# A change to a kernel

A Trainium2 kernel in raw Bass. Each change is traced through the code before it is run; then its result is given, and at the end why.

## The inputs

From the reference program:

~~~python
D_MODEL = 1024
BATCH = 1
SEQ = 512
DEPTH = 1
DEC_BATCH = 8
DEC_SEQ = 8
PAST_LEN = 4096
PAGE_SIZE = 128
N_HEADS = 8
HEAD_DIM = 64
D_ATTN = N_HEADS * HEAD_DIM
D_CV = D_MODEL // 2
D_MIX = D_ATTN + D_CV
D_IN = 3 * D_ATTN + 2 * D_CV
MOBA_BLOCK = 256
MOBA_TOPK = 3
CV_WIDTH = 31
D_FF = 2816
FFN_CONV_WIDTH = 3
Q_CHUNK = 16
RMS_EPS = 1e-6
LN_EPS = 1e-5
kernel_name = 'hymba_moba_conformer_convffn_step'
_drawn_inputs = setup_inputs
def setup_inputs(seed: int = 0) -> dict:
    key = jax.random.key(seed)
    ks = jax.random.split(key, 24)
    f32 = jnp.float32
    n_pages = PAST_LEN // PAGE_SIZE
    n_phys = (DEC_BATCH * n_pages * 5 + 3) // 4
    def nrm(k, shape, s):
        return jax.random.normal(k, shape, f32) * s
    def gain(k, shape):
        return 1.0 + 0.02 * jax.random.normal(k, shape, f32)
    perm = jax.random.permutation(ks[2], n_phys)
    page_table = perm[:DEC_BATCH * n_pages].reshape(DEC_BATCH, n_pages).astype(jnp.int32)
    return {
        'x_prompt': nrm(ks[0], (BATCH, SEQ, D_MODEL), 1.0),
        'x_sample': nrm(ks[1], (DEC_BATCH, DEC_SEQ, D_MODEL), 1.0),
        'cache_k': nrm(ks[3], (DEPTH, n_phys, PAGE_SIZE, N_HEADS, HEAD_DIM), 1.0),
        'cache_v': nrm(ks[4], (DEPTH, n_phys, PAGE_SIZE, N_HEADS, HEAD_DIM), 1.0),
        'page_table': page_table,
        'state_cv': nrm(ks[5], (DEPTH, DEC_BATCH, CV_WIDTH - 1, D_CV), 0.5),
        'state_ffn': nrm(ks[6], (DEPTH, DEC_BATCH, FFN_CONV_WIDTH - 1, 2 * D_FF), 1.0),
        'g_pre_mix': gain(ks[7], (DEPTH, D_MODEL)),
        'w_in': nrm(ks[8], (DEPTH, D_MODEL, D_IN), D_MODEL ** -0.5),
        'b_in': nrm(ks[9], (DEPTH, D_IN), 0.02),
        'w_cv_dw': nrm(ks[10], (DEPTH, CV_WIDTH, D_CV), CV_WIDTH ** -0.5),
        'b_cv_dw': nrm(ks[11], (DEPTH, D_CV), 0.02),
        'g_cv_ln': gain(ks[12], (DEPTH, D_CV)),
        'b_cv_ln': nrm(ks[13], (DEPTH, D_CV), 0.02),
        'w_cv_pw': nrm(ks[14], (DEPTH, D_CV, D_CV), D_CV ** -0.5),
        'b_cv_pw': nrm(ks[15], (DEPTH, D_CV), 0.02),
        'w_out': nrm(ks[16], (DEPTH, D_MIX, D_MODEL), D_MIX ** -0.5),
        'g_post_mix': gain(ks[17], (DEPTH, D_MODEL)),
        'g_pre_ffn': gain(ks[18], (DEPTH, D_MODEL)),
        'w_up': nrm(ks[19], (DEPTH, D_MODEL, 2 * D_FF), D_MODEL ** -0.5),
        'w_ffn_dw': nrm(ks[20], (DEPTH, FFN_CONV_WIDTH, 2 * D_FF), FFN_CONV_WIDTH ** -0.5),
        'b_ffn_dw': nrm(ks[21], (DEPTH, 2 * D_FF), 0.02),
        'w_down': nrm(ks[22], (DEPTH, D_FF, D_MODEL), D_FF ** -0.5),
        'g_post_ffn': gain(ks[23], (DEPTH, D_MODEL)),
    }
def setup_inputs(seed=0):
    import zlib
    import numpy as np
    out = dict(_drawn_inputs(seed))
    spreads = {}
    factors = {'g_pre_mix': 2.697,
     'g_cv_ln': 3.085,
     'b_cv_ln': 3.387,
     'g_post_mix': 3.481,
     'g_pre_ffn': 2.876,
     'b_ffn_dw': 3.319,
     'g_post_ffn': 17.818,
     'b_cv_pw': 5.526}
    for name, (base, spread) in spreads.items():
        noise = np.random.default_rng([zlib.crc32(name.encode()), seed]).standard_normal(out[name].shape)
        drawn = base * np.exp(spread * noise) if base else spread * noise
        out[name] = __import__('jax').numpy.asarray(drawn.astype(out[name].dtype))
    for name, factor in factors.items():
        out[name] = (out[name] * factor).astype(out[name].dtype)
    return out
~~~

## The kernel

This version passes the check below. Parts that the changes do not touch are left out, as marked.

~~~python
from contextlib import ExitStack
import concourse.bass as bass
from concourse import mybir
ALU = mybir.AluOpType
ACT = mybir.ActivationFunctionType
AX = mybir.AxisListType
F32 = mybir.dt.float32
F32R = mybir.dt.float32r
I32 = mybir.dt.int32
BF16 = mybir.dt.bfloat16
P = 128
D = 1024
KC = D // P
TP_ = 512
NB, NT = 8, 8
TS = NB * NT
TOK = TP_ + TS
HALF = TOK // 2
TT = 5
H, DH = 8, 64
HP = H // 2
# ... lines 22 to 30 left out
DFF = 2816
FT_N = DFF // P
UXS = 2 + NT
UXW = 2 + TP_ + NB * UXS
# ... lines 35 to 48 left out
def tok(t):
    return P if t < 4 else TS
class Steps:
    def __init__(self, eng, sem, base=0):
        self.eng, self.sem, self.base, self.n = eng, sem, base, 0
    def then(self, ins):
        self.n += 1
        ins.then_inc(self.sem, 1)
        self.eng.wait_ge(self.sem, self.base + self.n)
def build_layer(nc, a):
    ctx = ExitStack()
    with ctx:
# ... lines 61 to 70 left out
        hT_ = sb("hT", [P, KC * TOK])
        base["A"] = nc.sbuf_base
        A = sb("A", [P, 19064])
        base["B"] = nc.sbuf_base
        B = sb("B", [P, 30720])
        def rounded(name, mem, off, *dims):
            start = base["hT" if mem is hT_ else "A" if mem is A else "B"]
            return nc.alloc_sbuf_tensor_at(name, [P, *dims], F32R, offset=start + 4 * off)
# ... lines 79 to 81 left out
        def at(mem, off, *dims):
            n = 1
            for d in dims:
                n *= d
            v = mem[:, off:off + n]
            if len(dims) == 2:
                return v.rearrange("p (a b) -> p a b", a=dims[0])
            if len(dims) == 3:
                return v.rearrange("p (a b c) -> p a b c", a=dims[0], b=dims[1])
            if len(dims) == 4:
                return v.rearrange("p (a b c d) -> p a b c d", a=dims[0], b=dims[1], c=dims[2])
            return v
# ... lines 94 to 100 left out
        dwv = cst("dw").rearrange("p (u f j) -> p u f j", u=2, f=FT_N)
        hT = hT_[:, :].rearrange("p (k t) -> p k t", k=KC)
        mixT = hT
        qZ = at(A, 0, HP, 2, TP_)
        kP = at(A, 4096, HP, TP_)
        vP = at(A, 6144, TT, DA)
        glu = at(A, 8704, CT, GLUW)
        conv = at(A, 12088, CT, TOK)
        oT = at(A, 14392, NB, P)
        qR = at(A, 15416, 2 * H, TS)
        qS = at(A, 16440, 2 * H, 32)
        kTs = at(A, 16952, HP, TS)
        kOwn = at(A, 17208, 2 * H, TS)
        sig = at(A, 18232, TOK)
        qTs = at(A, 18232, HP, TS)
        kN = at(B, 0, 4, 4, DA)
        kT = at(B, 8192, 4, 2 * H, P)
        vN = at(B, 16384, 4, 4, DA)
        wz = at(B, 24576, KC, 2, P)
        S = at(B, 26624, 2, 1024)
        pT = at(B, 28672, 2, SUPER, P)
        rank = at(B, 28672, 2 * BLK * BLK)
        rankv = rank.rearrange("p (g n m) -> p g n m", g=2, n=BLK)
        vT = at(B, 28672, TP_)
        xA = at(B, 8192, TT, D)
        junkA = at(B, 13312, D)
        histN = at(B, 14336, 2, DA)
        bvB = at(B, 15360, DA)
        wq = at(B, 16384, KC, DA)
        wv = wq
        wk = at(B, 26624, KC, DA)
        pP = at(B, 0, 2, 4, TP_)
        pPT = at(B, 4096, 2, 4, TP_)
# ... lines 134 to 140 stand in the diff
        sq = at(B, 21120, CT, TOK)
        histF = at(B, 24576, 2 * DFF)
        gluS = at(A, 17208, CT, TS)
        wo = at(B, 0, KC, D)
        t1 = at(A, 0, 2, D)
        junk = at(A, 2048, D)
        h2raw = at(A, 3072, 2, TP_)
        h2hi = rounded("h2hi", A, 14392, KC, TOK)
        h2lo = rounded("h2lo", B, 24576, KC, TOK)
        fT = at(A, 0, FT_N, TOK)
        histT = at(A, 12672, 2, FT_N, 16)
        last = at(A, 13376, 2, FT_N, 18)
        ux = at(B, 0, 2, 2, UXW)
# ... lines 154 to 167 stand in the diff
        ss = small[:, 0:8]
        rstd = small[:, 8:16]
        bsum, bmax, pen, tA, tB, tC = (small[:, 32 + 32 * i:64 + 32 * i] for i in range(6))
        mcol = small[:, 224:256]
        nb = small[:, 16:18]
        rs = small[:, 18:22]
        rsum = small[:, 22:24]
# ... lines 175 to 185 left out
        wdw = at(small, 332, 2, 2, 4)
# ... lines 187 to 199 left out
        TB = [banks["tp0"], banks["tp1"]]
        OB, SM = banks["ob"], banks["sm"]
        own_ps = SM[:, 0:128].rearrange("p (g k) -> p g k", g=2)
        den_ps = OB[:, 384:385]
        names = """c_loaded x_loaded pt_loaded hist_loaded bv_loaded wq_loaded wk_loaded wv_loaded
# ... lines 205 to 210 left out
            mask_put tail_conv xr_loaded wpw_loaded gpost_loaded histf_loaded wo_loaded wu_full0 wu_full1 wd_full0 wd_full1 h2_raw h2_hi wu_hi wu_lo wd_hi wd_lo ft_hi ft_lo
# ... lines 212 to 224 left out
        def _(sp):
# ... lines 226 to 236 left out
            def load_k(b, u):
                for i, pg in enumerate(page_numbers(b, u)):
                    sp.dma_start(kN[:, u % 4, i, :], ck[bass.ds(pg, 1)].rearrange("a k n -> (a k) n")).then_inc(kn_full[u % 4], 16)
            def load_v(b, u):
                for i, pg in enumerate(page_numbers(b, u)):
                    sp.dma_start(vN[32 * i:32 * i + 32, u % 4, :, :],
                                 cv[bass.ds(pg, 1)].rearrange("a (g r) n -> (a r) g n", g=4)).then_inc(v_full[u % 4], 16)
# ... lines 244 to 250 left out
            def wz_glu(i):
                sp.dma_start(wz[:, :, 0, :], w_in[:, :, bass.ds(4 * DA + i * P, P)]).then_inc(s["wz_full"], 16)
                sp.dma_start(wz[:, :, 1, :], w_in[:, :, bass.ds(3 * DA + i * P, P)]).then_inc(s["wz_full"], 16)
            def wz_kv(i):
                sp.dma_start(wz[:, :, 0, :], w_in[:, :, bass.ds(2 * DA + i * P, P)]).then_inc(s["wz_full"], 16)
                sp.dma_start(wz[:, :, 1, :], w_in[:, :, bass.ds(DA + i * P, P)]).then_inc(s["wz_full"], 16)
            def step(b, last, load_w):
# ... lines 258 to 261 left out
                if not last:
# ... lines 263 to 268 left out
                if not last:
# ... lines 270 to 280 left out
            with sp.Fori(0, 4) as i:
                step(i, False, lambda: w1(i))
            with sp.Fori(0, 3) as i:
                step(i + 4, False, lambda: w2(i))
            step(7, True, lambda: w2(3))
            sp.wait_ge(s["scores_done"], 4 * NB)
            sp.wait_ge(s["p_turned"], 4 * NB + START)
            sp.wait_ge(s["pv_done"], SUPER * NB + START)
# ... lines 289 to 298 stand in the diff
                for u in range(2):
                    sp.dma_start(wu[slot][:, :, u, :], w_up[:, :, bass.ds(f * P + u * DFF, P)]).then_inc(wu_full[slot], 16)
            sp.wait_ge(s["pw_done"], 2 * CT)
# ... lines 302 to 308 stand in the diff
                    load_up(i * 2 + (2 + slot), slot)
            w_dn = a["w_down"][0].rearrange("(k p) n -> p k n", p=P)
            wd_full = [s["wd_full0"], s["wd_full1"]]
            def load_down(nh, kk, slot):
# ... lines 313 to 318 stand in the diff
                    load_down(0, i * 2 + (2 + j), j)
            sp.wait_ge(s["wd_lo"], 9)
            load_down(0, 10, 0)
            with sp.Fori(0, 5) as i:
                for j in range(2):
                    sp.wait_ge(s["wd_lo"], i * 2 + (10 + j))
                    load_down(1, i * 2 + j, 1 - j)
# ... lines 326 to 330 left out
            for t in range(TT):
                sp.wait_ge(s["yo_ready0"], t + 1)
                sp.wait_ge(s["yo_ready1"], t + 1)
                dst = a["y_p"][0, t * P:(t + 1) * P, :] if t < 4 else a["y_s"].rearrange("b t n -> (b t) n")
                sp.dma_start(dst, yo[0:tok(t), t, :]).then_inc(s["stored_y"], 16)
# ... lines 336 to 339 left out
        def _(pe):
# ... lines 341 to 345 left out
            for t in range(TT):
                pe.wait_ge(s["x_scaled"], t + 1)
                for j in range(2):
# ... lines 349 to 351 left out
                    for k in range(4):
                        ins = pe.transpose(turn[n % 4][:, k * P:k * P + tok(t)],
                                           xA[0:tok(t), t, (4 * j + k) * P:(4 * j + k + 1) * P],
                                           ident[0:tok(t), 0:tok(t)])
# ... lines 356 to 477 left out
            pe.wait_ge(s["ot_put"], NB + START)
            nat = [TB[0], TB[1], SM, TB[0], TB[1]]
            for t in range(TT):
                if t >= 3:
                    pe.wait_ge(s["knat_put"], t - 2)
                for hp in range(HP):
                    src = kP[:, hp, t * P:(t + 1) * P] if t < 4 else kTs[:, hp, :]
# ... lines 485 to 491 left out
            pe.wait_ge(s["o_norm"], NB + START)
# ... lines 493 to 497 left out
            pe.wait_ge(s["s_put"], 4 * NB + START)
# ... lines 499 to 565 left out
            for m in range(CT):
                for half in range(2):
# ... lines 568 to 570 left out
                    for c in range(CT):
                        ins = pe.matmul(sb_[n % 4][:, 0:HALF], wpw[:, c, m * P:(m + 1) * P],
                                        conv[:, c, half * HALF:(half + 1) * HALF], start=(c == 0), stop=(c == CT - 1))
# ... lines 574 to 580 left out
            def mix_tile(t):
                m = tok(t)
                for nh in range(2):
                    if t >= 2:
                        pe.wait_ge(s["t1_put"], 2 * (t - 2) + nh + 1)
                    for k in range(KC):
                        ins = pe.matmul(sb_[2 * (t % 2) + nh][0:m, :], mixT[:, k, t * P:t * P + m],
                                        wo[:, k, nh * TP_:(nh + 1) * TP_], start=(k == 0), stop=(k == KC - 1))
                    ins.then_inc(s["mo_done"], 1)
            def h2_tile(t):
                m = tok(t)
# ... lines 592 to 605 left out
            bank8 = sb_ + turn2
            pe.wait_ge(s["h2_put"], 2 * TT)
            pe.wait_ge(s["t1_put"], 2 * TT)
            with pe.Fori(0, FT_N // 2) as i:
                for slot in range(2):
                    pe.wait_ge(s["wu_lo"], i * 2 + (slot + 1))
                    for u in range(2):
                        for half in range(2):
# ... lines 614 to 621 stand in the diff
            db = [[Z[0], Z[1], SC[0], SC[1], TB[0]], [TB[1], OB, SM, Z[0], Z[1]]]
            def down_pair(nh, kk, slot, first=False, last=False):
                pe.wait_ge(s["wd_lo"], kk + (11 * nh + 1))
                pe.wait_ge(s["ft_lo"], kk + (11 * nh + 1))
                order = [(k2, t) for t in range(TT) for k2 in range(2)] if last else [(k2, t) for k2 in range(2) for t in range(TT)]
                for k2, t in order:
                    m = tok(t)
                    if nh and first and k2 == 0:
                        if t >= 3:
                            pe.wait_ge(s["y0_put"], t - 2)
                        elif t == 0:
                            pe.wait_ge(s["ul_put"], 11)
                    for j, (x, w) in enumerate(((fThi, wdhi), (fThi, wdlo), (fTlo, wdhi))):
                        ins = pe.matmul(db[nh][t][0:m, :], x[:, slot, k2, t * P:t * P + m], w[:, slot, k2, :],
                                        start=(first and k2 == 0 and j == 0), stop=(last and k2 == 1 and j == 2))
                    if last and k2 == 1:
                        ins.then_inc(s["y_done"], 1)
                if not last:
                    ins.then_inc(s["dn_done"], 1)
            def states_to_rows():
                pe.wait_ge(s["last_put"], FT_N + 2)
                for n in range(11):
                    if n >= 3:
                        pe.wait_ge(s["ul_put"], n - 2)
                    for j in range(4):
                        g = 4 * n + j
                        ins = pe.transpose((TB[1], OB, SM)[n % 3][0:18, j * P:(j + 1) * P], last[:, g // FT_N, g % FT_N, :], ident)
                    ins.then_inc(s["ul_done"], 1)
            pe.wait_ge(s["ux_put"], 8 + 4 * FT_N)
            for nh in range(2):
# ... lines 652 to 654 left out
                with pe.Fori(0, 4) as i:
# ... lines 656 to 658 left out
                down_pair(nh, 10, nh, last=True)
        @block.scalar
        def _(act):
            act.dma_start(consts[:], a["consts"]).then_inc(s["c_loaded"], 16)
            act.dma_start(bvB[0:TS, :], a["b_in_v"].partition_broadcast(TS)).then_inc(s["bv_loaded"], 16)
# ... lines 664 to 671 left out
            act.activation(rstd[:, 0:TT], ss[:, 0:TT], ACT.Sqrt, bias=epsr, scale=1.0 / D).then_inc(s["x_summed"], 1)
# ... lines 673 to 700 left out
            def put_scores(b):
                act.wait_ge(s["p_turned"], b * 4 + START)
                act.wait_ge(s["vs_done"], 1)
                for j in range(4):
                    act.wait_ge(s["scores_done"], b * 4 + (j + 1))
                    act.activation(S[:, :, j * 256:(j + 1) * 256], SC[j % 2][:, :].rearrange("p (g k) -> p g k", g=2),
                                   ACT.Copy).then_inc(s["s_put"], 1)
# ... lines 708 to 716 left out
            def put_turned(b):
                act.wait_ge(s["pv_done"], b * 8 + START)
                for n in range(4):
                    act.wait_ge(s["p_turned"], b * 4 + (n + 1) + START)
                    act.activation(pT[:, n // 2, 4 * (n % 2):4 * (n % 2) + 4, :],
                                   TB[n % 2][:, :].rearrange("p (u r) -> p u r", u=4), ACT.Copy).then_inc(s["pt_put"], 1)
                act.wait_ge(s["own_turned"], b + 1 + START)
                act.activation(pTo[0:TS, :, :], SM[0:TS, P:3 * P].rearrange("p (g r) -> p g r", g=2), ACT.Copy).then_inc(s["pto_put"], 1)
            def put_out(b):
                act.wait_ge(s["ot_done"], b + 1 + START)
                act.nop()
                act.activation(oT[:, bass.ds(b, 1), :].rearrange("p a r -> p (a r)"), TB[0][:, 0:P], ACT.Copy).then_inc(s["ot_put"], 1)
            def glu_exps(i):
                act.wait_ge(s["g_exp"], i * 2 + START)
                act.nop()
                act.activation(small[:, 31:32], nbg[:, bass.ds(i, 1)], ACT.Copy).then_inc(s["g_bias"], 1)
# ... lines 733 to 738 left out
            def put_v(i):
# ... lines 740 to 742 left out
                act.activation(vT[:, 0:TP_], Z[0][:, :], ACT.Identity, bias=b_in[:, bass.ds(i + 8, 1)]).then_inc(s["v2_put"], 1)
            def put_kv(i):
                act.wait_ge(s["k2_done"], i + 1 + START)
                act.nop()
                act.activation(kP[:, bass.ds(i, 1), :].rearrange("p a t -> p (a t)"), Z[1][:, :], ACT.Identity,
                               bias=b_in[:, bass.ds(i + 4, 1)]).then_inc(s["k2_put"], 1)
                act.wait_ge(s["v2_turned"], i + 1)
                act.nop()
                act.activation(vP[:, 0:4, bass.ds(i * P, P)], TB[0][:, :].rearrange("p (t r) -> p t r", t=4),
                               ACT.Copy).then_inc(s["v2_home"], 1)
# ... lines 753 to 774 left out
            act.wait_ge(s["own_done"], NB)
            act.activation(gluS.rearrange("p c (b t) -> p c b t", b=NB), gs[:, :, :, CW - 1:SX], ACT.Copy).then_inc(s["glus_put"], 1)
            nat = [TB[0], TB[1], SM, TB[0], TB[1]]
            act.wait_ge(s["pv_done"], SUPER * NB + START)
            act.wait_ge(s["scores_done"], 4 * NB)
            for t in range(TT):
                act.wait_ge(s["knat_done"], t + 1)
                act.activation(kNat[0:tok(t), t, :], nat[t][0:tok(t), :], ACT.Copy).then_inc(s["knat_put"], 1)
            for r in range(2):
                act.wait_ge(s["glun_done"], r + 1)
                n = (CW - 1, TS)[r]
                act.activation(cvN[0:n, r, :], (SM, OB)[r][0:n, :], ACT.Copy).then_inc(s["glun_put"], 1)
# ... lines 787 to 796 left out
            act.dma_start(a["cv_s"][0][:, CW - 1 - NT:CW - 1, :], cvN[0:TS, 1, :]).then_inc(s["stored_kv"], 16)
            act.dma_start(a["cv_s"][0][:, 0:CW - 1 - NT, :], a["state_cv"][0][:, NT:CW - 1, :]).then_inc(s["stored_kv"], 16)
# ... lines 799 to 808 left out
            def p_turned(h):
                if h >= 2:
                    act.wait_ge(s["pv2_done"], h - 1)
                for kb in range(4):
                    act.wait_ge(s["pt2_done"], 4 * h + kb + 1)
                    act.activation(pPT[:, h % 2, kb, kb * P:TP_], TB[kb % 2][:, kb * P:TP_], ACT.Copy).then_inc(s["ptt_put"], 1)
            p_exps(0)
            for h in range(H):
# ... lines 817 to 819 left out
                if h == ST1_AFTER:
                    for half in range(2):
                        act.wait_ge(s["st1_done"], half + 1)
                        act.activation(mu[:, half * HALF:(half + 1) * HALF], TB[half][:, 0:HALF], ACT.Copy,
                                       scale=1.0 / DA).then_inc(s["mu_put"], 1)
                if h == ST2_AFTER:
                    for half in range(2):
                        act.wait_ge(s["st2_done"], half + 1)
                        act.activation(sd[:, half * HALF:(half + 1) * HALF], TB[half][:, 0:HALF], ACT.Sqrt, bias=epsl,
                                       scale=1.0 / DA).then_inc(s["sd_put"], 1)
            act.wait_ge(s["ln_ready"], 1)
            act.activation(sq, conv, ACT.Sigmoid).then_inc(s["sg_put"], 1)
            for m in range(CT):
                for half in range(2):
                    n = 2 * m + half
# ... lines 835 to 840 stand in the diff
                m = tok(t)
                for nh in range(2):
                    act.wait_ge(s["mo_done"], 2 * t + nh + 1)
                    if 2 * t + nh:
                        act.wait_ge(s["mo_sq"], 2 * t + nh)
                    if t and nh == 0:
# ... lines 847 to 855 stand in the diff
                act.wait_ge(s["mo_sq"], 2 * t + 2)
# ... lines 857 to 862 stand in the diff
            bank8 = sb_ + [TB[0], TB[1], OB, SM]
            act.sem_inc(s["ux_put"], 8)
            def up_step(i, slot, split_next=True):
# ... lines 866 to 872 stand in the diff
                for u in range(2):
                    for half in range(2):
                        n = 2 * u + half
                        act.wait_ge(s["up_done"], i * 8 + (4 * slot + n + 1 + START))
                        bk = bank8[4 * slot + n]
                        if half == 0:
                            ins = act.activation(ux[:, slot, u, 2:2 + HALF], bk[:, 0:HALF], ACT.Copy)
                        else:
                            r = TP_ - HALF
                            act.activation(ux[:, slot, u, 2 + HALF:2 + TP_], bk[:, 0:r], ACT.Copy)
                            ins = act.activation(ux[:, slot, u, 2 + TP_:UXW].rearrange("p (b x) -> p b x", b=NB)[:, :, 2:UXS],
                                                 bk[:, r:HALF].rearrange("p (b t) -> p b t", b=NB), ACT.Copy)
                        ins.then_inc(s["ux_put"], 1)
                act.wait_ge(s["g_conv"], i * 2 + (slot + 1))
                act.activation(sg2[:, slot, :], cvo[:, slot, 0, :], ACT.Sigmoid).then_inc(s["g_sig"], 1)
            with act.Fori(0, FT_N // 2 - 1) as i:
                for slot in range(2):
                    up_step(i, slot)
            up_step(FT_N // 2 - 1, 0)
# ... lines 892 to 898 stand in the diff
                if nh and isinstance(kk, int) and kk < 2:
                    act.wait_ge(s[("dn_done", "y_done")[kk]], (10, TT)[kk])
# ... lines 901 to 908 stand in the diff
                act.wait_ge(s["y_done"], 5 * nh + t + 1)
                if 5 * nh + t:
                    act.wait_ge(s["y_sq"], 5 * nh + t)
                act.activation(junkY[0:m, :], y_banks[nh][t][0:m, :], ACT.Square,
                               accum_out=ss2[0:m, 2 * t + nh:2 * t + nh + 1]).then_inc(s["y_sq"], 1)
            for nh in range(2):
# ... lines 915 to 919 left out
                with act.Fori(0, 4) as i:
# ... lines 921 to 923 left out
            def scale_left(t):
                m = tok(t)
                act.wait_ge(s["y_inv"], t + 1)
                act.activation(yo[0:m, t, 0:TP_], y0[0:m, t, :], ACT.Copy, scale=r2[0:m, t:t + 1]).then_inc(s["yo_left"], 1)
            for t in range(TT):
                m = tok(t)
                y_square(1, t)
                act.wait_ge(s["y_sum"], t + 1)
                act.activation(r2[0:m, t:t + 1], r2[0:m, t:t + 1], ACT.Sqrt, bias=epsr[0:m], scale=1.0 / D).then_inc(s["y_rt"], 1)
# ... lines 933 to 936 left out
        def _(dve):
            for n in ("z1_put", "o_norm"):
                dve.sem_inc(s[n], START)
            me = Steps(dve, s["dve_step"])
            dve.wait_ge(s["x_summed"], 1)
            me.then(dve.reciprocal(rstd[:, 0:TT], rstd[:, 0:TT]))
            for t in range(TT):
                dve.tensor_scalar(xA[0:tok(t), t, :], xA[0:tok(t), t, :], rstd[0:tok(t), t:t + 1], None, ALU.mult).then_inc(s["x_scaled"], 1)
            dve.wait_ge(s["c_loaded"], 16)
            dve.tensor_scalar(nbg, b_in[:, 16:20], -1.0, None, ALU.mult)
            turn = [TB[0], TB[1], SC[0], SC[1]]
            gpre = cst("g_pre")
            for t in range(TT):
                for j in range(2):
# ... lines 951 to 953 left out
                    dve.tensor_tensor(hT[:, 4 * j:4 * j + 4, t * P:t * P + m],
                                      turn[n % 4][:, :].rearrange("p (k t) -> p k t", k=4)[:, :, 0:m],
                                      gpre[:, 4 * j:4 * j + 4].unsqueeze(2).to_broadcast([P, 4, m]), ALU.mult).then_inc(s["ht_ready"], 1)
            dve.wait_ge(s["pool_set"], 1)
            for hp in range(HP):
# ... lines 959 to 962 left out
                dve.tensor_scalar(qTs[:, hp, :], Z[1][:, TP_ - HALF:HALF], b_in[:, hp:hp + 1], None,
                                  ALU.add).then_inc(s["zq_putV"], 1)
# ... lines 965 to 986 left out
            dve.tensor_tensor(vP[0:TS, 4, :], TB[1][0:TS, :], bvB[0:TS, :], ALU.add).then_inc(s["vs_put"], 1)
# ... lines 988 to 991 left out
            def softmax(b):
# ... lines 993 to 1025 left out
                for g in range(2):
                    dve.tensor_tensor(S4[:, BLK * g:BLK * g + BLK], S4[:, BLK * g:BLK * g + BLK],
                                      pen[:, BLK * g:BLK * g + BLK].unsqueeze(2).to_broadcast([P, BLK, 64]),
                                      ALU.add).then_inc(s["nb_ready"], 1)
                assert me.n == SOFT, me.n
            def row_sums(b):
                dve.wait_ge(s["probs_ready"], b * 3 + 3)
                dve.wait_ge(s["den_done"], b + START)
                dve.tensor_tensor(rsum, rs[:, 0:2], rs[:, 2:4], ALU.add).then_inc(s["rsum_ready"], 1)
            def norm_out(b):
# ... lines 1036 to 1039 left out
                dve.tensor_scalar(oN[:, :], OB[:, 0:P], rden, None, ALU.mult).then_inc(s["o_norm"], 1)
            def glu_values(i):
                dve.wait_ge(s["g_exp"], i * 2 + 2 + START)
                dve.tensor_scalar(sig, sig, 1.0, None, ALU.add).then_inc(s["sig_ready"], 1)
# ... lines 1044 to 1049 left out
                dve.scalar_tensor_tensor(gi[:, CW - 1:CW - 1 + HALF], Z[0][:, 0:HALF], ba, sig[:, 0:HALF],
                                         ALU.add, ALU.mult).then_inc(s["z1_put"], 1)
# ... lines 1052 to 1054 left out
                dve.scalar_tensor_tensor(gi[:, GX:GLUW].rearrange("p (b x) -> p b x", b=NB)[:, :, CW - 1:SX],
                                         Z[1][:, r:HALF].rearrange("p (b t) -> p b t", b=NB), ba,
                                         sig[:, TP_:TOK].rearrange("p (b t) -> p b t", b=NB),
                                         ALU.add, ALU.mult).then_inc(s["z1_put"], 1)
# ... lines 1059 to 1074 left out
            def taps(i):
                for n in range(TAPS):
# ... lines 1077 to 1080 left out
                    dve.scalar_tensor_tensor(y1_, x1_[:, :, bass.ds(j, NT)], w, y1_, ALU.mult, ALU.add).then_inc(s["tail_conv"], 1)
# ... lines 1082 to 1087 left out
            dve.tensor_scalar(y1_, x1_[:, :, 0:NT], w0, b0, ALU.mult, ALU.add).then_inc(s["tail_conv"], 1)
# ... lines 1089 to 1091 left out
            dve.wait_ge(s["ot_put"], NB + START)
            dve.wait_ge(s["k2_done"], 4 + START)
            for e in range(2):
                for x in range(2):
                    row = slice(64 * e, 64 * e + 64)
                    src = oT[row].rearrange("p b (g x h q) -> p g b x h q", g=2, x=2, h=4)[:, :, :, x, 2 * x + e, :]
                    dst = mixT[row, 0:HP, TP_:TOK].rearrange("p (g x) (b q) -> p g x b q", x=2, b=NB)[:, :, x]
# ... lines 1099 to 1105 left out
            def p_stats(h):
                j = 4 * (h % 2)
                for t in range(4):
                    dve.wait_ge(s["ps_done"], 4 * h + t + 1)
                    me.then(dve.tensor_reduce(pm[:, j + t:j + t + 1], sb_[t][:, 0:(t + 1) * P], AX.X, ALU.max))
                    dve.tensor_scalar(pnb[:, j + t:j + t + 1], pm[:, j + t:j + t + 1], -SCALE, None, ALU.mult).then_inc(s["pnb_ready"], 1)
            def p_norms(h):
# ... lines 1113 to 1115 left out
                for t in range(4):
                    n = (t + 1) * P
                    dve.tensor_scalar(pP[:, h % 2, t, 0:n], pP[:, h % 2, t, 0:n], prr[:, j + t:j + t + 1], None,
                                      ALU.mult).then_inc(s["pnorm"], 1)
# ... lines 1120 to 1133 left out
            for r in range(2):
                dve.wait_ge(s["hf_done"], r + 1)
                if r == 0:
                    dve.wait_ge(s["ln_ready"], 1)
                    dve.wait_ge(s["sg_put"], 1)
                    dve.tensor_tensor(conv, conv, sq, ALU.mult).then_inc(s["c_ready"], 1)
                    dve.wait_ge(s["pw_done"], 2 * CT)
                dve.tensor_copy(histT[:, r, :, :], TB[r][:, 0:FT_N * 16].rearrange("p (f x) -> p f x", x=16)).then_inc(s["hf_put"], 1)
            dve.wait_ge(s["gpost_loaded"], 16)
            dve.wait_ge(s["xr_loaded"], 32)
            me2 = Steps(dve, s["mo_step"])
            turn2 = [TB[0], TB[1], OB, SM]
            gffn = cst("g_ffn")
            def put_h2(t):
                m = tok(t)
                for j in range(2):
# ... lines 1150 to 1153 left out
                    dve.tensor_tensor(h2raw[:, n % 2, :].rearrange("p (k t) -> p k t", k=4)[:, :, 0:m],
                                      turn2[n % 4][:, :].rearrange("p (k t) -> p k t", k=4)[:, :, 0:m],
                                      gffn[:, 4 * j:4 * j + 4].unsqueeze(2).to_broadcast([P, 4, m]), ALU.mult).then_inc(s["h2_raw"], 1)
            for t in range(TT):
                m = tok(t)
                dve.wait_ge(s["mo_sq"], 2 * t + 2)
                dve.tensor_tensor(r2[0:m, t:t + 1], ss2[0:m, 2 * t:2 * t + 1], ss2[0:m, 2 * t + 1:2 * t + 2], ALU.add).then_inc(s["mo_sum"], 1)
                dve.wait_ge(s["mo_rt"], t + 1)
                me2.then(dve.reciprocal(r2[0:m, t:t + 1], r2[0:m, t:t + 1]))
                if t >= 2:
                    dve.wait_ge(s["h2_done"], 2 * (t - 2) + 2)
                for nh in range(2):
                    cols = slice(nh * TP_, (nh + 1) * TP_)
                    dve.scalar_tensor_tensor(t1[0:m, t % 2, cols], sb_[2 * (t % 2) + nh][0:m, :], r2[0:m, t:t + 1],
                                             gPost[0:m, cols], ALU.mult, ALU.mult).then_inc(s["t1_put"], 1)
                dve.wait_ge(s["t1_put"], 2 * t + 2)
                dve.tensor_tensor(x1[0:m, t, :], x1[0:m, t, :], t1[0:m, t % 2, :], ALU.add).then_inc(s["x1_ready"], 1)
                dve.wait_ge(s["x1_ready"], t + 1)
                if t:
                    put_h2(t - 1)
                dve.wait_ge(s["x1_rt"], t + 1)
                me2.then(dve.reciprocal(r3[0:m, t:t + 1], r3[0:m, t:t + 1]))
# ... lines 1176 to 1215 stand in the diff
                        dve.tensor_tensor(y0[0:m, t, :], y_banks[0][t][0:m, :], gFfn[0:m, 0:TP_], ALU.mult).then_inc(s["y0_put"], 1)
                rest_pair(nh, 1, 1 - nh)
                if nh == 0:
                    for n in range(11):
                        dve.wait_ge(s["ul_done"], n + 1)
                        dve.tensor_copy(histF[0:18, n * TP_:(n + 1) * TP_], (TB[1], OB, SM)[n % 3][0:18, :]).then_inc(s["ul_put"], 1)
                with dve.Fori(0, 4) as i:
                    for j in range(2):
                        rest_pair(nh, i * 2 + (2 + j), (nh + j) % 2)
                rest_pair(nh, 10, nh)
            me4 = Steps(dve, s["y_step"])
            def right_half(t):
                m = tok(t)
                cols = slice(TP_, D)
                me4.then(dve.tensor_tensor(yo[0:m, t, cols], y_banks[1][t][0:m, :], gFfn[0:m, cols], ALU.mult))
# ... lines 1231 to 1233 left out
                dve.scalar_tensor_tensor(yo[0:m, t, cols], yo[0:m, t, cols], r2[0:m, t:t + 1], x1[0:m, t, cols],
                                         ALU.mult, ALU.add).then_inc(s["yo_ready1"], 1)
            for t in range(TT):
                m = tok(t)
                dve.wait_ge(s["y_sq"], TT + t + 1)
                dve.tensor_tensor(r2[0:m, t:t + 1], ss2[0:m, 2 * t:2 * t + 1], ss2[0:m, 2 * t + 1:2 * t + 2], ALU.add).then_inc(s["y_sum"], 1)
                right_half(t)
        @block.gpsimd
        def _(pool):
            pool.memset(A[:, 0:4096], 0.0)
# ... lines 1244 to 1254 left out
            me = Steps(pool, s["conv_step"])
            pool.wait_ge(s["c_loaded"], 16)
            pool.wait_ge(s["hist_put"], 2)
            for i in range(CT - 1):
# ... lines 1259 to 1261 left out
                gx = glu[:, i, GX:GLUW].rearrange("p (b x) -> p b x", b=NB)
                for j in range(CW):
                    w = w_cv[:, i, j:j + 1]
                    dst = prod if j else conv[:, i, :]
                    ds = dst[:, TP_:TOK].rearrange("p (b t) -> p b t", b=NB)
                    bias = [ALU.mult] if j else [ALU.mult, ALU.add]
                    b2 = None if j else w_cv[:, i, CW:CW + 1]
                    pool.tensor_scalar(dst[:, 0:TP_], glu[:, i, j:j + TP_], w, b2, *bias)
                    me.then(pool.tensor_scalar(ds, gx[:, :, j:j + NT], w, b2, *bias))
                    if j:
                        ins = pool.tensor_tensor(conv[:, i, :], conv[:, i, :], prod, ALU.add)
                        if j < CW - 1:
                            me.then(ins)
# ... lines 1275 to 1277 left out
            pool.wait_ge(s["mu_put"], 2)
            me.then(pool.tensor_tensor(conv, conv, mu.unsqueeze(1).to_broadcast([P, CT, TOK]), ALU.subtract))
            pool.tensor_tensor(sq, conv, conv, ALU.mult).then_inc(s["sq_ready"], 1)
            pool.wait_ge(s["sd_inv"], 1)
            me.then(pool.tensor_tensor(conv, conv, sd.unsqueeze(1).to_broadcast([P, CT, TOK]), ALU.mult))
            for c in range(CT):
                ins = pool.tensor_scalar(conv[:, c, :], conv[:, c, :], cst("g_ln")[:, c:c + 1], cst("b_ln")[:, c:c + 1], ALU.mult, ALU.add)
# ... lines 1285 to 1301 stand in the diff
            pool.wait_ge(s["hf_put"], 2)
            pool.memset(ux[:, :, :, 0:2], 0.0)
            pool.sem_inc(s["last_put"], 2)
            def up_step(i, slot, split_next=True):
                f = i * 2 + slot
                uh = ux[:, slot, :, 2 + TP_:UXW].rearrange("p u (b x) -> p u b x", b=NB)
                pool.wait_ge(s["cv_done"], f + 1)
                for u in range(2):
                    pool.tensor_copy(wdw[:, slot, u, :], dwv[:, u, bass.ds(f, 1), :].rearrange("p a j -> p (a j)"))
                    ins = pool.tensor_copy(uh[:, u, :, 0:2], histT[:, u, bass.ds(f, 1), :].rearrange("p a (b w) -> p (a b) w", w=2))
                ins.then_inc(s["taps_put"], 1)
                if split_next:
                    rest_up(f + 1, 1 - slot)
                pool.wait_ge(s["ux_put"], f * 4 + (8 + 4))
                for u in range(2):
                    lu = last[:, u, bass.ds(f, 1), :].rearrange("p a x -> p (a x)")
                    pool.tensor_copy(lu[:, 0:2], ux[:, slot, u, TP_:TP_ + 2])
                    ins = pool.tensor_copy(lu[:, 2:18].rearrange("p (b w) -> p b w", w=2), uh[:, u, :, UXS - 2:UXS])
                ins.then_inc(s["last_put"], 1)
            with pool.Fori(0, FT_N // 2 - 1) as i:
                for slot in range(2):
                    up_step(i, slot)
            up_step(FT_N // 2 - 1, 0)
            up_step(FT_N // 2 - 1, 1, split_next=False)
            with pool.Fori(0, FT_N // 2) as i:
# ... lines 1327 to 1329 left out
            for t in range(TT):
                m = tok(t)
                pool.wait_ge(s["yo_left"], t + 1)
                pool.tensor_tensor(yo[0:m, t, 0:TP_], yo[0:m, t, 0:TP_], x1[0:m, t, 0:TP_], ALU.add).then_inc(s["yo_ready0"], 1)
def _tables():
# ... lines 1335 to 1339 left out
    key = np.arange(2 * TS) - (TS - NT)
# ... lines 1341 to 1385 left out
~~~

## The check

Each version is built for the chip and then run in the instruction-level simulator with its race detector on. The run must end, and the outputs must be finite and agree with the reference within bounds. A version can fail by a data race, a semaphore race, a deadlock, NaN or inf, wrong values, a read of memory that it has not written, or a refusal by the build. The simulator fills memory that was never written with NaN and refuses most reads of bytes that still belong to an earlier tile. The race detector takes semaphore waits and drains, with what follows from them, as order. Queue order serves between TensorE's matmuls and transposes, except in the row-tile case below; on another engine it does not order a compute instruction's write after an earlier compute instruction's read, whatever the distance. It also counts as data races, when nothing orders them, two engines on one PSUM bank and 32-partition quadrant, reads included; two matmuls from different row tiles of one tiling mode into one bank and quadrant; and two Pool instructions in which different Q7 cores both read or both write the same 16 partitions, the cores being counted from each operand's start partition. A wait on an engine's compute instruction covers its earlier compute instructions. Most reads of SBUF or PSUM bytes last written under another tensor's name are refused, padding included.

## Change 1, to the kernel above

~~~diff
--- before.py
+++ after.py
@@ -134,7 +134,7 @@
         x1 = at(B, 8192, TT, D)
         kNat = at(B, 13312, TT, DA)
         wpw = at(B, 15872, CT, DA)
-        gPost = at(B, 17920, D)
+        gPost = at(A, 4096, D)
         cvN = at(B, 18944, 2, DA)
         mu = at(B, 19968, TOK)
         sd = at(B, 20544, TOK)
@@ -154,14 +154,14 @@
         cvo = at(B, 2376, 2, 2, TOK)
         sg2 = at(B, 4680, 2, TOK)
         wu = [at(B, 13312 + 2048 * i, KC, 2, P) for i in range(2)]
-        wuhi = rounded("wuhi", hT_, 0, 2, KC, 2 * P)
+        wuhi = [rounded("wuhi0", B, 17408, KC, 2 * P), rounded("wuhi1", hT_, 2048, KC, 2 * P)]
         wulo = rounded("wulo", B, 19968, 2, KC, 2 * P)
         wd = at(B, 5832, 2, 2, TP_)
         wdhi = rounded("wdhi", hT_, 0, 2, 2, TP_)
         wdlo = rounded("wdlo", hT_, 2048, 2, 2, TP_)
         fThi = rounded("fThi", A, 14392, 2, 2, TOK)
         fTlo = rounded("fTlo", A, 14392 + 4 * TOK, 2, 2, TOK)
-        gFfn = at(B, 18944, D)
+        gFfn = at(B, 2560, D)
         y0 = at(B, 0, TT, TP_)
         yo = at(B, 13312, TT, D)
         junkY = at(B, 4680, TP_)
@@ -289,10 +289,10 @@
             sp.dma_start(wpw, a["w_cv_pw"][0].rearrange("(k p) n -> p k n", p=P)).then_inc(s["wpw_loaded"], 16)
             sp.dma_start(x1[:, 0:4, :], a["x_prompt"][0].rearrange("(t p) n -> p t n", p=P)).then_inc(s["xr_loaded"], 16)
             sp.dma_start(x1[0:TS, 4, :], a["x_sample"].rearrange("b t n -> (b t) n")).then_inc(s["xr_loaded"], 16)
-            sp.dma_start(gPost, a["g_post_mix"][0].partition_broadcast(P)).then_inc(s["gpost_loaded"], 16)
             sp.dma_start(histF[0:16, :], a["state_ffn"][0].rearrange("b w n -> (b w) n")).then_inc(s["histf_loaded"], 16)
             sp.wait_ge(s["pv2_done"], H)
             sp.dma_start(wo, a["w_out"][0].rearrange("(k p) n -> p k n", p=P)).then_inc(s["wo_loaded"], 16)
+            sp.dma_start(gPost, a["g_post_mix"][0].partition_broadcast(P)).then_inc(s["gpost_loaded"], 16)
             w_up = a["w_up"][0].rearrange("(k p) n -> p k n", p=P)
             wu_full = [s["wu_full0"], s["wu_full1"]]
             def load_up(f, slot):
@@ -302,7 +302,6 @@
             sp.wait_ge(s["stored_kv"], 16 * 7)
             load_up(0, 0)
             load_up(1, 1)
-            sp.dma_start(gFfn, a["g_post_ffn"][0].partition_broadcast(P)).then_inc(s["gffn_loaded"], 16)
             with sp.Fori(0, FT_N // 2 - 1) as i:
                 for slot in range(2):
                     sp.wait_ge(s["wu_lo"], i * 2 + (slot + 1))
@@ -313,6 +312,9 @@
                 sp.dma_start(wd[:, slot, :, :], w_dn[:, bass.ds(kk * 2, 2), nh * TP_:(nh + 1) * TP_]).then_inc(wd_full[slot], 16)
             load_down(0, 0, 0)
             load_down(0, 1, 1)
+            sp.wait_ge(s["ft_ready"], FT_N)
+            sp.wait_ge(s["last_put"], FT_N + 2)
+            sp.dma_start(gFfn, a["g_post_ffn"][0].partition_broadcast(P)).then_inc(s["gffn_loaded"], 16)
             with sp.Fori(0, 4) as i:
                 for j in range(2):
                     sp.wait_ge(s["wd_lo"], i * 2 + (j + 1))
@@ -614,8 +616,8 @@
                             n = 2 * u + half
                             pe.wait_ge(s["ux_put"], i * 8 + (4 * slot + n + 1))
                             for k in range(KC):
-                                for j, (w, x) in enumerate(((wuhi, h2hi), (wuhi, h2lo), (wulo, h2hi))):
-                                    ins = pe.matmul(bank8[4 * slot + n][:, 0:HALF], w[:, slot, k, u * P:(u + 1) * P],
+                                for j, (w, x) in enumerate(((wuhi[slot][:, k], h2hi), (wuhi[slot][:, k], h2lo), (wulo[:, slot, k], h2hi))):
+                                    ins = pe.matmul(bank8[4 * slot + n][:, 0:HALF], w[:, u * P:(u + 1) * P],
                                                     x[:, k, half * HALF:(half + 1) * HALF],
                                                     start=(k == 0 and j == 0), stop=(k == KC - 1 and j == 2))
                             ins.then_inc(s["up_done"], 1)
@@ -835,6 +837,12 @@
                     act.wait_ge(s["pw_done"], n + 1)
                     act.activation(mixT[:, 4 + m, half * HALF:(half + 1) * HALF], sb_[n % 4][:, 0:HALF], ACT.Identity,
                                    bias=cst("b_pw")[:, m:m + 1]).then_inc(s["pw_put"], 1)
+            def h2_upper(t):
+                for j in range(2):
+                    n = 2 * t + j
+                    act.wait_ge(s["h2_raw"], n + 1)
+                    raw = h2raw[:, n % 2, :].rearrange("p (k t) -> p k t", k=4)[:, :, 0:tok(t)]
+                    act.activation(h2hi[:, 4 * j:4 * j + 4, t * P:t * P + tok(t)], raw, ACT.Copy).then_inc(s["h2_hi"], 1)
             wu_full = [s["wu_full0"], s["wu_full1"]]
             act.wait_ge(s["pv2_done"], H)
             for t in range(TT):
@@ -847,9 +855,9 @@
                         act.wait_ge(s["x1_sq"], t)
                     act.activation(junk[0:m, 0:TP_], sb_[2 * (t % 2) + nh][0:m, :], ACT.Square,
                                    accum_out=ss2[0:m, 2 * t + nh:2 * t + nh + 1]).then_inc(s["mo_sq"], 1)
-                if t == TT - 1:
+                if t == 0:
                     act.wait_ge(wu_full[0], 32)
-                    act.activation(wuhi[:, 0, :, :], wu[0].rearrange("p k u n -> p k (u n)"), ACT.Copy).then_inc(s["wu_hi"], 1)
+                    act.activation(wuhi[0][:, :, :], wu[0].rearrange("p k u n -> p k (u n)"), ACT.Copy).then_inc(s["wu_hi"], 1)
                 act.wait_ge(s["mo_sum"], t + 1)
                 act.activation(r2[0:m, t:t + 1], r2[0:m, t:t + 1], ACT.Sqrt, bias=epsr[0:m], scale=1.0 / D).then_inc(s["mo_rt"], 1)
                 act.wait_ge(s["x1_ready"], t + 1)
@@ -857,6 +865,9 @@
                 act.activation(junk[0:m, :], x1[0:m, t, :], ACT.Square, accum_out=ss3[0:m, t:t + 1]).then_inc(s["x1_sq"], 1)
                 act.wait_ge(s["x1_sq"], t + 1)
                 act.activation(r3[0:m, t:t + 1], ss3[0:m, t:t + 1], ACT.Sqrt, bias=epsr[0:m], scale=1.0 / D).then_inc(s["x1_rt"], 1)
+                if t:
+                    h2_upper(t - 1)
+            h2_upper(TT - 1)
             act.wait_ge(s["h2_put"], 2 * TT)
             act.wait_ge(s["mo_done"], 2 * TT)
             act.wait_ge(s["t1_put"], 2 * TT)
@@ -866,7 +877,7 @@
                 if split_next:
                     act.wait_ge(wu_full[1 - slot], i * 32 + 32 * (slot + 1))
                     act.wait_ge(s["up_done"], i * 8 + (4 * slot + START))
-                    act.activation(wuhi[:, 1 - slot, :, :], wu[1 - slot].rearrange("p k u n -> p k (u n)"),
+                    act.activation(wuhi[1 - slot][:, :, :], wu[1 - slot].rearrange("p k u n -> p k (u n)"),
                                    ACT.Copy).then_inc(s["wu_hi"], 1)
                 act.wait_ge(s["cv_done"], i * 2 + (slot + 1))
                 act.wait_ge(s["last_put"], i * 2 + (slot + 1))
@@ -892,7 +903,6 @@
             up_step(FT_N // 2 - 1, 1, split_next=False)
             wd_full = [s["wd_full0"], s["wd_full1"]]
             act.wait_ge(s["up_done"], 4 * FT_N + START)
-            act.wait_ge(s["ft_ready"], FT_N)
             def split_pair(nh, kk, slot):
                 c = 11 * nh
                 act.wait_ge(wd_full[slot], kk * 8 + 8 * (c + 2 - slot))
@@ -901,8 +911,13 @@
                 elif not isinstance(kk, int) or kk >= 2:
                     act.wait_ge(s["dn_done"], kk + (10 * nh - 1))
                     act.nop()
+                if nh == 0 and isinstance(kk, int):
+                    act.wait_ge(s["ft_ready"], 2 * kk + 2)
+                elif nh == 0:
+                    act.wait_ge(s["ft_ready"], FT_N)
+                    act.nop()
+                act.activation(fThi[:, slot, :, :], fT[:, bass.ds(kk * 2, 2), :], ACT.Copy).then_inc(s["ft_hi"], 1)
                 act.activation(wdhi[:, slot, :, :], wd[:, slot, :, :], ACT.Copy).then_inc(s["wd_hi"], 1)
-                act.activation(fThi[:, slot, :, :], fT[:, bass.ds(kk * 2, 2), :], ACT.Copy).then_inc(s["ft_hi"], 1)
             y_banks = [[Z[0], Z[1], SC[0], SC[1], TB[0]], [TB[1], OB, SM, Z[0], Z[1]]]
             def y_square(nh, t):
                 m = tok(t)
@@ -1176,40 +1191,46 @@
                 dve.tensor_scalar(t1[0:m, t % 2, :], x1[0:m, t, :], r3[0:m, t:t + 1], None, ALU.mult).then_inc(s["h2_ready"], 1)
             put_h2(TT - 1)
             dve.sem_inc(s["cv_done"], 2)
-            with dve.Fori(0, FT_N // 2) as i:
-                for slot in range(2):
-                    me3 = Steps(dve, s["f_step"], i * 10 + 5 * slot)
-                    dve.wait_ge(s["taps_put"], i * 2 + (slot + 1))
-                    for u in range(2):
-                        dve.wait_ge(s["ux_put"], i * 8 + (8 + 4 * slot + 2 * u + 2))
-                        src, dst = ux[:, slot, u, :], cvo[:, slot, u, :]
-                        ps_in = src[:, 2 + TP_:UXW].rearrange("p (b x) -> p b x", b=NB)
-                        ps_out = dst[:, TP_:TOK].rearrange("p (b t) -> p b t", b=NB)
-                        w = wdw[:, slot, u, :]
-                        dve.tensor_scalar(dst[:, 0:TP_], src[:, 0:TP_], w[:, 0:1], w[:, 3:4], ALU.mult, ALU.add)
-                        me3.then(dve.tensor_scalar(ps_out, ps_in[:, :, 0:NT], w[:, 0:1], w[:, 3:4], ALU.mult, ALU.add))
-                        for j in (1, 2):
-                            dve.scalar_tensor_tensor(dst[:, 0:TP_], src[:, j:j + TP_], w[:, j:j + 1], dst[:, 0:TP_], ALU.mult, ALU.add)
-                            ins = dve.scalar_tensor_tensor(ps_out, ps_in[:, :, j:j + NT], w[:, j:j + 1], ps_out, ALU.mult, ALU.add)
-                            if j == 2:
-                                ins.then_inc(s[("g_conv", "cv_done")[u]], 1)
-                            else:
-                                me3.then(ins)
-                    dve.wait_ge(s["g_sig"], i * 2 + (slot + 1))
-                    me3.then(dve.tensor_tensor(cvo[:, slot, 0, :], cvo[:, slot, 0, :], sg2[:, slot, :], ALU.mult))
-                    dve.wait_ge(s["cv_done"], i * 2 + (slot + 3))
-                    dve.tensor_tensor(fT[:, bass.ds(i * 2 + slot, 1), :].rearrange("p a t -> p (a t)"), cvo[:, slot, 0, :],
-                                      cvo[:, slot, 1, :], ALU.mult).then_inc(s["ft_ready"], 1)
-                    assert me3.n == 5, me3.n
             def rest_pair(nh, kk, slot):
                 dve.wait_ge(s["ft_hi"], kk + (11 * nh + 1))
                 dve.tensor_tensor(fTlo[:, slot, :, :], fT[:, bass.ds(kk * 2, 2), :], fThi[:, slot, :, :].bitcast(F32),
                                   ALU.subtract).then_inc(s["ft_lo"], 1)
+            def up_step(i, slot, last=False):
+                me3 = Steps(dve, s["f_step"], i * 10 + 5 * slot)
+                dve.wait_ge(s["taps_put"], i * 2 + (slot + 1))
+                for u in range(2):
+                    dve.wait_ge(s["ux_put"], i * 8 + (8 + 4 * slot + 2 * u + 2))
+                    src, dst = ux[:, slot, u, :], cvo[:, slot, u, :]
+                    ps_in = src[:, 2 + TP_:UXW].rearrange("p (b x) -> p b x", b=NB)
+                    ps_out = dst[:, TP_:TOK].rearrange("p (b t) -> p b t", b=NB)
+                    w = wdw[:, slot, u, :]
+                    dve.tensor_scalar(dst[:, 0:TP_], src[:, 0:TP_], w[:, 0:1], w[:, 3:4], ALU.mult, ALU.add)
+                    me3.then(dve.tensor_scalar(ps_out, ps_in[:, :, 0:NT], w[:, 0:1], w[:, 3:4], ALU.mult, ALU.add))
+                    for j in (1, 2):
+                        dve.scalar_tensor_tensor(dst[:, 0:TP_], src[:, j:j + TP_], w[:, j:j + 1], dst[:, 0:TP_], ALU.mult, ALU.add)
+                        ins = dve.scalar_tensor_tensor(ps_out, ps_in[:, :, j:j + NT], w[:, j:j + 1], ps_out, ALU.mult, ALU.add)
+                        if j == 2:
+                            ins.then_inc(s[("g_conv", "cv_done")[u]], 1)
+                        else:
+                            me3.then(ins)
+                if last:
+                    rest_pair(0, 0, 0)
+                dve.wait_ge(s["g_sig"], i * 2 + (slot + 1))
+                me3.then(dve.tensor_tensor(cvo[:, slot, 0, :], cvo[:, slot, 0, :], sg2[:, slot, :], ALU.mult))
+                dve.wait_ge(s["cv_done"], i * 2 + (slot + 3))
+                dve.tensor_tensor(fT[:, bass.ds(i * 2 + slot, 1), :].rearrange("p a t -> p (a t)"), cvo[:, slot, 0, :],
+                                  cvo[:, slot, 1, :], ALU.mult).then_inc(s["ft_ready"], 1)
+                assert me3.n == 5, me3.n
+            with dve.Fori(0, FT_N // 2 - 1) as i:
+                for slot in range(2):
+                    up_step(i, slot)
+            up_step(FT_N // 2 - 1, 0)
+            up_step(FT_N // 2 - 1, 1, last=True)
             y_banks = [[Z[0], Z[1], SC[0], SC[1], TB[0]], [TB[1], OB, SM, Z[0], Z[1]]]
             dve.wait_ge(s["gffn_loaded"], 16)
             for nh in range(2):
-                rest_pair(nh, 0, nh)
                 if nh:
+                    rest_pair(nh, 0, nh)
                     for t in range(TT):
                         m = tok(t)
                         dve.wait_ge(s["y_sq"], t + 1)
@@ -1285,17 +1306,14 @@
             ins.then_inc(s["ln_ready"], 1)
             def rest_up(n, slot):
                 pool.wait_ge(s["wu_hi"], n + 1)
-                pool.tensor_tensor(wulo[:, slot, :, :], wu[slot].rearrange("p k u n -> p k (u n)"), wuhi[:, slot, :, :].bitcast(F32),
+                pool.tensor_tensor(wulo[:, slot, :, :], wu[slot].rearrange("p k u n -> p k (u n)"), wuhi[slot][:, :, :].bitcast(F32),
                                    ALU.subtract).then_inc(s["wu_lo"], 1)
+            rest_up(0, 0)
             for n in range(2 * TT):
                 t, j = n // 2, n % 2
                 m = tok(t)
-                if n == 2 * TT - 2:
-                    rest_up(0, 0)
                 raw = h2raw[:, n % 2, :].rearrange("p (k t) -> p k t", k=4)[:, :, 0:m]
                 hi = h2hi[:, 4 * j:4 * j + 4, t * P:t * P + m]
-                pool.wait_ge(s["h2_raw"], n + 1)
-                pool.tensor_copy(hi, raw).then_inc(s["h2_hi"], 1)
                 pool.wait_ge(s["h2_hi"], n + 1)
                 pool.tensor_tensor(h2lo[:, 4 * j:4 * j + 4, t * P:t * P + m], raw, hi.bitcast(F32), ALU.subtract).then_inc(s["h2_put"], 1)
             pool.wait_ge(s["mo_done"], 2 * TT)
~~~

### Trace

1. Hunks in order.
 - `gPost`: B 17920 to A 4096, 1024 floats.
 - `wuhi`: one tensor in `hT_` becomes `wuhi0` (B 17408, 2048 floats) and `wuhi1` (`hT_` 2048).
 - `gFfn`: B 18944 to B 2560.
 - sp: the `gPost` DMA goes behind `pv2_done`; the `gFfn` DMA goes behind `ft_ready` 22 and `last_put` 24.
 - PE: operand indexing of `wuhi`.
 - act: new `h2_upper` (`h2_raw`, `h2_hi`); the first weight split moves from t=4 to t=0; `split_pair` gets its own `ft_ready` waits and writes `fThi` before `wdhi`.
 - DVE: `up_step` is peeled, and `rest_pair(0, 0, 0)` moves into the last one.
 - Pool: `rest_up(0, 0)` comes first; the h2 copy is gone.

2. `gPost` at A 4096..5120 lies on `kP` (4096..6144). Could the DMA land while kP is still read? Its visible readers are PE: the natural-layout transposes and prompt attention, both before the last PV. sp has `sp.wait_ge(s["pv2_done"], H)` above it. `h2raw` is 3072..4096 and `t1`, `junk` lie lower, so all end before it. DVE reads it after `gpost_loaded`. `fT` covers 4096 from f=7 on; the readers incremented `t1_put`, and DVE waited `t1_put` 2t+2. Closed.

3. `wuhi0` at B 17408..19456. Neighbours: `wu` ends at 15360+2048 = 17408, `wulo` starts at 19968, both clear. Overlaps include `wpw` (15872..17920), `cvN` (18944..19968), and later `yo` (13312..18432). Act first writes it at t=0.
 - `wpw`: act has already waited `pw_done` to 8 in its `pw_put` loop.
 - `cvN`: `act.wait_ge(wu_full[0], 32)` needs `load_up(0, 0)`, which sp issues after `stored_kv` 16*7, so the stores have read it.
 - `yo` tile 4 takes 17408..18432 under name B, after the down products, which follow every `up_done`; its 64 rows are written before they are read.
 The old `gPost` and `gFfn`, which would collide, are both moved.

4. `wuhi1` at `hT_` 2048..4096 overlays `mixT`. Its first write is in act's `up_step(0, 0)`, after `act.wait_ge(s["mo_done"], 2 * TT)`, so the mix products have read it. `wdlo` later covers the same bytes. Pool writes that behind `wd_hi`, and act reaches `wd_hi` only after `up_done` 4*22+START. Pool's own last read of `wuhi1` reaches that point through `wu_lo` and PE. The operand `wuhi[slot][:, k]` is [P, 256], sliced to 128 columns by u: same shape as before, still F32R written by ACT.

5. `rest_up(0, 0)` now runs first on Pool and writes `wulo` slot 0, B 19968..22016: `mu`, `sd`, and `sq` from 21120. Is anyone still reading them? DVE reads `sq` in `conv*sq`, which increments `c_ready` and feeds the pw products. Pool waits `wu_hi` 1; act raises it after `pw_done` 8 and `mo_done` 1. PE's wait on `c_ready` stands in left-out lines 499-565, but those products read the multiplied `conv`. DVE also passes `ln_ready` first, which covers Pool's own reads. This closes on that chain.

6. Does Pool blocking there starve anything? Act at t=0 needs `wu_full[0]`, thus sp: `pv2_done`, `pw_done`, `stored_kv`. None needs Pool after `ln_ready`. No cycle.

7. `h2_upper(t-1)` runs at the end of act's iteration t. It waits `h2_raw` 2(t-1)+1 and +2.
 - t=1: DVE in iteration 1 issues `x1_ready`, then `put_h2(0)`, then waits `x1_rt` 2. Act gives `x1_rt` 2 before `h2_upper(0)`, and `put_h2(0)` needs only PE's h2 tile 0, whose `h2_ready` DVE gave in iteration 0.
 - t=3: `put_h2(2)` writes n=4,5 into h2raw buffers that n=2,3 used; those were consumed by `h2_upper(1)` in act's iteration 2 and then Pool.
 - Last: `h2_upper(4)` follows the loop, as does `put_h2(4)`.
 The reuse wait of h2raw is in left-out lines 1150-1153. If it is on `h2_put`, then Pool's subtract comes after `h2_hi`, so it covers act's read too. PE never waits on act here beyond `mo_sq`, via `t1_put`.

8. `h2hi` (A 14392..19000) is now written by act. Older users include oT, qR, kTs, gluS. Act sits behind `mo_done` and `h2_raw`, which DVE gives after its own reads of oT. Pool waits `h2_hi` n+1 and reads raw through the chain DVE, act, Pool. `h2lo` over `histF` is reached through `h2_raw`, after `hf_done`. The activation has F32 in, F32R out, and partitions in dim 0.

9. `gFfn` at B 2560..3584 lies in `cvo` (2376..4680). `y0` ends at 2560, so they touch without overlap. The last readers of `cvo` are act's sigmoid and DVE's product; `ft_ready` 22 follows both, since DVE waited `g_sig`. Does sp's wait deadlock? Both first `load_down`s are issued before it. `last_put` totals 2+22 = 24. `ft_ready` 22 needs DVE's last step.

10. That step: DVE with i=10, slot=1 raises `g_conv` 22 and `cv_done` 24, then `rest_pair(0, 0, 0)` waits `ft_hi` 1. Act, after `g_conv` 22, issues the sigmoid without needing DVE, then `split_pair(0, 0, 0)`: `wd_full[0]` 16 (loaded), `up_done` 88+START (PE needs only `ux_put` and `wu_lo`), `ft_ready` 2 (long reached). So `ft_hi` comes, and DVE goes on to `g_sig`. `me3` counts 2+2+1 = 5. The parameter `last` hides the tile, which this function does not use.

11. Reads of `fT`: kk=0 needs rows 0,1 and waits 2; kk=1 waits 4; in the loop 22. DVE's reads stand behind `ft_hi`, so its own writes are complete. `fTlo` (16696..19000) covers `h2hi`, and `ft_hi` implies all `up_done`. Then DVE waits `gffn_loaded`; sp has what it needs. Act's kk=2 waits `dn_done` 1, from PE after `ft_lo` 1: already given.

12. The removed act wait `ft_ready` 22 also protected `sg2` (4680..5832) against `junkY`. `y_square(0, t)` comes after the loop's `ft_ready` FT_N wait, so that still holds. PE's down banks wait `ux_put` 8+88.

13. Weighing: no fault found. The riskiest new access is the early `wuhi0`/`wulo` write over `wpw`, `cvN`, `sq`, closed by act's `pw_done` waits and `act.wait_ge(wu_full[0], 32)`; second is DVE's `rest_pair` inside the last step, closed by act's sigmoid coming first. What remains open is only in left-out waits. The forecast is that it passes.

Verdict before the run: it passes the check (chance of passing: 86 in 100).

### Result

The version passed the check.

## Why change 1 passed

A near version failed with a data race:

~~~text
RaceCondition: Single-core race (core 0)
WRITE(B) without proper synchronization with prior op WRITE(B) which is DVE instruction #931, but this WRITE is only synchronized with DVE instructions through #929. The current op is SDMA packets on HWDGE queue of SP (qSPDynamicHW) engines 0,1,2,3,4,5,6,7,8,9,10,11,12,13,14,15 (#586 on engine 0).
Prior Instruction I-7578 : DVE TensorTensor wait:S[g_sig]>=22 out=[dt.float32@B_set+3528:[[30720, 128], [1, 576]]] in=[dt.float32@B_set+3528:[[30720, 128], [1, 576]], dt.float32@B_set+5256:[[30720, 128], [1, 576]]] op=AluOpType.mult  update:S[f_step]++1
[cut]
~~~

From that version to this one:

~~~diff
--- before.py
+++ after.py
@@ -313,5 +313,5 @@
             load_down(0, 0, 0)
             load_down(0, 1, 1)
-            sp.wait_ge(s["cv_done"], FT_N + 2)
+            sp.wait_ge(s["ft_ready"], FT_N)
             sp.wait_ge(s["last_put"], FT_N + 2)
             sp.dma_start(gFfn, a["g_post_ffn"][0].partition_broadcast(P)).then_inc(s["gffn_loaded"], 16)
~~~

The easiest place to break was `gFfn = at(B, 2560, D)`, floats 2560 to 3584 of B. It lies inside `cvo`, which starts at 2376 and holds 576 floats per slot and half, so `cvo[:, 1, 0, :]` begins at 2376 + 1152 = 3528 and shares its first 56 floats with `gFfn`. DVE's last step writes that block again after raising `cv_done`, in `me3.then(dve.tensor_tensor(cvo[:, slot, 0, :], ...))`, behind `g_sig` 22.

The line that keeps it right is `sp.wait_ge(s["ft_ready"], FT_N)`. The last `ft_ready` sits on the final product, which DVE issues after its own wait on that multiplication and which reads `cvo` last.

The near version waited on `cv_done` at `FT_N + 2` = 24, met by the last tap. In program order `rest_pair(0, 0, 0)` and then the multiplication follow that tap, which fits the message: synchronized through #929, conflicting with #931, the TensorTensor at `B_set+3528`. The message names this pair. The rule, a wait on an engine's compute instruction covers its earlier compute instructions, comes from the stated check; that this later one is not covered comes from the message; the overlap and order come from the code.

The act waits on `pw_done` and `wu_full[0]` order the early `wuhi0` write after `wpw` and `cvN`.

The trace in hindsight. The forecast was right. Step 9 decided it: it places `gFfn` in `cvo` and closes on `ft_ready` 22, exactly what the near run shows to be needed. Step 13 ranked another access as riskiest. Step 5 says "`mo_done` 1"; act waits `2 * t + nh + 1` for both halves, so `wu_hi` 1 follows `mo_done` 2. Step 7's last sentence is false: `t1_put` also stands behind act's `mo_rt`, and `h2_ready` behind act's `x1_rt`, so PE waits on more of act than `mo_sq`; this closes no cycle, since at t=0 act's added wait needs only sp, which waits on earlier work, and what `h2_upper(t-1)` waits for needs of act only what it has already raised. Steps 2 (prompt attention's reads of `kP`, which are not printed), 4 (Pool's `wdlo` write), 5 (`c_ready`), 7 (h2raw reuse, PE's h2 waits) and 12 (place of `y_square(0, t)`) rested partly on left-out lines. The pass settles these in the simulator, and the doubt over a cycle through `rest_pair(0, 0, 0)`; the chip was not run.

To carry over. When a DMA target is moved onto a working buffer, check that the semaphore it waits on is raised by the buffer's last access, by a later compute instruction of the same engine if that access is a compute instruction's, or behind a wait or drain that covers that access, not by an earlier stage after which the same engine writes the buffer again.
